# A change to a kernel

A Trainium2 kernel in raw Bass. Each change is traced through the code before it is run; then its result is given, and at the end why.

## The inputs

From the reference program:

~~~python
D_MODEL = 1024
BATCH = 1
SEQ = 256
DEPTH = 2
CTX_LEN = 256
GRID_W = 64
N_MOD = 6
CONV_DIM = 512
CONV_K = 31
MLA_HEADS = 8
Q_LORA = 384
KV_LORA = 256
QK_NOPE = 64
QK_ROPE = 32
V_HEAD = 64
QK_HEAD = QK_NOPE + QK_ROPE
AXIS_PAIRS = QK_ROPE // 4
ROPE_THETA = 10000.0
SOFTMAX_SCALE = 1.0 / math.sqrt(QK_HEAD)
Q_BLOCK = 128
GMLP_DIM = 512
GMLP_GROUPS = 8
GMLP_GROUP_DIM = GMLP_DIM // GMLP_GROUPS
CHUNK = 128
N_BRANCH = 3
COL_Q = 2 * CONV_DIM
COL_KV = COL_Q + Q_LORA
COL_KR = COL_KV + KV_LORA
COL_GM = COL_KR + QK_ROPE
COL_GATE = COL_GM + 2 * GMLP_DIM
IN_DIM = COL_GATE + N_BRANCH * D_MODEL
D_FF = 2816
N_EXPERTS = 8
TOP_K = 2
D_FF_EXPERT = 3584
MOE_BLOCK = 128
N_DENSE_LAYERS = (DEPTH + 1) // 2
N_MOE_LAYERS = DEPTH // 2
RMS_EPS = 1e-6
LN_EPS = 1e-5
kernel_name = "hybrid_conv_mla_gmlp_moe_dit"
~~~

The reference program's inputs, by name, type and shape:

~~~text
x: float32 [1, 256, 1024]
c: float32 [1, 1024]
ctx: float32 [1, 256, 1024]
c_ctx: float32 [1024]
w_mod: float32 [2, 1024, 6144]
b_mod: float32 [2, 6144]
norm_g: float32 [2, 4, 1024]
w_in: float32 [2, 1024, 5792]
b_gate: float32 [2, 3072]
conv_dw: float32 [2, 31, 512]
conv_db: float32 [2, 512]
conv_ln_g: float32 [2, 512]
conv_ln_b: float32 [2, 512]
w_conv_out: float32 [2, 512, 1024]
q_norm_g: float32 [2, 384]
w_uq: float32 [2, 384, 768]
kv_norm_g: float32 [2, 256]
w_ukv: float32 [2, 256, 1024]
w_attn_out: float32 [2, 512, 1024]
gmlp_ln_g: float32 [2, 512]
gmlp_ln_b: float32 [2, 512]
w_spatial: float32 [2, 8, 128, 128]
b_spatial: float32 [2, 8, 128]
w_gmlp_out: float32 [2, 512, 1024]
w_out: float32 [2, 1024, 1024]
ffn_w13: float32 [1, 1024, 5632]
ffn_w2: float32 [1, 2816, 1024]
router_w: float32 [1, 1024, 8]
moe_w13: float32 [1, 8, 1024, 7168]
moe_w2: float32 [1, 8, 3584, 1024]
~~~

## The kernel

This version passes the check below. Parts that the changes do not touch are left out, as marked.

~~~python
from contextlib import ExitStack
import numpy as np
import concourse.bass as bass
from concourse import mybir
F32 = mybir.dt.float32
F32R = mybir.dt.float32r
I32 = mybir.dt.int32
U32 = mybir.dt.uint32
ACT = mybir.ActivationFunctionType
ALU = mybir.AluOpType
AX = mybir.AxisListType
P = 128
D = 1024
KD = D // P
LAT = 256
TOK = 512
LAYERS = 2
HEADS = 8
QK_HEAD = 96
NOPE = 64
VH = 64
CONV = 512
TAPS = 31
PAD = TAPS // 2
GATES = 3
FF = 2816
FF_TILES = FF // P
FF_GROUPS = (8, 8, 6)
EXPERTS = 8
FFE = 3584
SLOTS = 128
CH = 1024
RAW = 4
SPLIT = 3
TAPS_CA = (5, 5, 5, 5)
TAPS_UNIT = (2, 3)
TAPS_GV = 5
SCALE = QK_HEAD ** -0.5
RMS_EPS = 1e-6
LN_EPS = 1e-5
PARAMS = (("b_mod", 48), ("norm_g", 32), ("b_gate", 24), ("conv_dw", 4 * TAPS), ("conv_db", 4),
          ("conv_ln_g", 4), ("conv_ln_b", 4), ("q_norm_g", 3), ("kv_norm_g", 2), ("gmlp_ln_g", 4),
          ("gmlp_ln_b", 4))
PCOL = {}
NPAR = 0
# ... lines 46 to 48 left out
NB = 7
HN = FFE // NB
KQ = HN // P
STEPS = []
for _q in range(1, NB + 1):
    STEPS += [("a", _q, 0), ("turn", _q - 1, 0)]
    if _q == 1:
        STEPS.append(("scatter", 0, 0))
    STEPS.append(("g", _q, 0))
    if _q == 1:
        STEPS.append(("scatter", 0, 1))
    STEPS += [("w2", _q - 1, 0), ("w2", _q - 1, 1)]
STEPS.insert(STEPS.index(("a", NB - 1, 0)), ("gather", 0, 0))
def parts_of(kind):
    return {"a": 2, "g": 2, "w2": 1}.get(kind, 0)
ECHUNKS = [(*_s, _p) for _s in STEPS for _p in range(parts_of(_s[0]))]
EPRE = 4
EFIRST = ECHUNKS.index(("a", NB, 0, 0))
ECH = KD // 2 * HN
EN = 6 * NB
ERAW = 6
ESPLIT = 6
BLOCKS_MIN, BLOCKS_MAX = 4, 11
BLOCKS = BLOCKS_MAX + 1
RC = 468
VECS = 6
MOD_START = 2 * KD
MOD_A = 3
MOD_B = 8
MODS = [(L, g, k) for L in range(LAYERS) for g in range(VECS) for k in range(KD)]
MOD_COL = 256
# ... lines 80 to 126 left out
CHUNK, ACC, PART = plan()
XLO_0 = 8 + 5 + 4 + 4 + 8 + 8 + FF_TILES
SQ_ALL = 2 * (KD + 5 + 4 + 4 + KD + KD) + KD
def stored(c):
    return (c - EFIRST) % EN
class Counts:
    def __init__(self):
        self.n = {}
    def next(self, s, k=1):
        self.n[s] = self.n.get(s, 0) + k
        return self.n[s]
def build(nc, A, out):
    with ExitStack() as ctx:
        at = [16512]
        def place(name, shape, dt, where=None):
            size = 4 * int(np.prod(shape[1:]))
            if where is None:
                where = at[0]
                at[0] += (size + 31) // 32 * 32
            return nc.alloc_sbuf_tensor_at(name, shape, dt, offset=where)
        def sem(name):
            return ctx.enter_context(nc.semaphore(name))
# ... lines 149 to 197 left out
        UPW = 4 * 2 * (LAT + 2 * PAD) * 4
# ... lines 199 to 206 left out
        V = place("V", [P, 4, HEADS * VH], F32, w1 + 16384)
# ... lines 208 to 228 left out
        ah_at = base + 4 * CH * (RAW + 2 * SPLIT)
        assert ring_a[4] + 4 * ECH <= ah_at and u0 == ah_at + 4 * 4 * ECH
        eraw = [place(f"eraw{i}", [P, ECH], F32, w) for i, w in
                enumerate([ah_at + 4 * ECH * i for i in range(4)] + ring_c[7:9])]
# ... lines 233 to 240 left out
        at[0] = ring_a[4] + 4 * ECH + 4 * HN
        rw = place("rw", [P, KD, EXPERTS], F32)
        rrp = place("rrp", [P, 2, BLOCKS], F32)
        wtp = place("wtp", [P, 2, BLOCKS + 1], F32)
        ids_f = place("ids_f", [P, BLOCKS], F32)
        ids_i = place("ids_i", [P, BLOCKS], I32)
        niter_i = place("niter_i", [P, 1], I32)
        assert at[0] <= ah_at, (at[0], ah_at)
        U = rc[:, 0:128]
        tri = rc[:, 128:400].rearrange("p (b c) -> p b c", b=17)
        eid16, thr16, roff16 = rc[:, 400:416], rc[:, 416:432], rc[:, 432:448]
        blk, idx8 = rc[:, 448:448 + BLOCKS], rc[:, 460:468]
        at[0] = ring_c[8] + 4 * ECH
# ... lines 254 to 274 left out
        before = place("before", [P, 17], F32)
# ... lines 276 to 283 left out
        S = place("S", [P, 2, SLOTS], F32, wsT_at)
# ... lines 285 to 288 left out
        def ftok(t, k, nk=1):
            return hres[:, k:k + nk, LAT + t * P:LAT + (t + 1) * P]
        ps = [ctx.enter_context(nc.psum_tensor(f"bank{i}", [P, 512], F32)) for i in range(8)]
        acc_bank = ps[0:2]
        STAT, MISC = ps[2], ps[3]
        sc_bank = ps[4:6]
        TB = ps[6]
# ... lines 296 to 348 left out
        e_lo = sem("e_lo")
        e_used = sem("e_used")
# ... lines 351 to 359 left out
        niter_ready = sem("niter_ready")
# ... lines 361 to 371 left out
        y_hi = sem("y_hi")
        y_lo = sem("y_lo")
        sct_psum = sem("sct_psum")
# ... lines 375 to 378 left out
        def p_(L, name, i=0, n=1):
            c = PCOL[name] + i
            return par[L][:, c:c + n]
        def streams(n):
            return [(0, LAT, 0)] + ([(LAT, TOK, 1)] if n == TOK else [])
        def live(L):
            return TOK if L < LAYERS - 1 else LAT
        def mod_bank(v):
            return (STAT if 2 <= v < VECS else sc_bank[v % 2])[:, 0:256]
        def column_bank(v):
            return STAT if 2 <= v < VECS else MISC
        UNITS = {L: [(j, h, t) for j in range(4) for h in range(2) for t in range(live(L) // P)]
                 for L in range(LAYERS)}
        def pair_units(L):
            return len(UNITS[L]) // 4
        def query_pair(L, s):
            j, r = divmod(s + 3, pair_units(L))
            if s == 0:
                return 0
            return j if r == 0 and 1 <= j < 4 else None
        def output_pair(L, s):
            j, r = divmod(s - 3, pair_units(L))
            return j - 1 if r == 0 and 1 <= j <= 4 else None
        def qT_of(j):
            return qT2 if j % 2 else qT
        def keys_of(t):
            return (0, TOK) if t < 2 else (LAT, TOK)
        def taken(eng, key):
            a = ACC[key]
            eng.wait_ge(acc_free[a % 2], a // 2 + 1)
# ... lines 409 to 411 left out
        def _(sp):
# ... lines 413 to 416 left out
            for i in range(MOD_START):
                sp.dma_start(mod_s[i][:], A["mod"][i]).then_inc(mods_landed[i], 16)
                if i == KD:
                    for L in range(LAYERS):
                        sp.dma_start(par[L][:], A["par"][L]).then_inc(par_landed, 16)
            def fetch(expert, c, place_):
                sp.dma_start(eraw[place_ % ERAW][:], expert[:, c].rearrange("a p n -> (a p) n")
                             ).then_inc(raw_e[place_ % ERAW], 16)
            def fetch_first(i):
                fetch(A["moe"][0:1], stored(i + (EFIRST if i < EPRE else -EPRE)), i)
            total = len(CHUNK)
            for c in range(total):
# ... lines 429 to 438 left out
                for L in range(LAYERS):
                    if c == CHUNK[("gv", L, 2)]:
                        sp.wait_ge(sc_ready, sum(len(UNITS[i]) for i in range(L + 1)))
                        sp.dma_start(wsT[:], A["wsT"][L]).then_inc(layer_landed, 16)
                        sp.dma_start(bsp[:], A["bsp"][L]).then_inc(layer_landed, 16)
# ... lines 444 to 447 left out
            sp.wait_ge(ft_in, KD)
            for i in range(4, EPRE + ERAW):
                if i >= ERAW:
                    sp.wait_ge(e_lo, i - ERAW + 1)
                fetch_first(i)
            sp.wait_ge(niter_ready, 1)
            n_iter = sp.value_load(niter_i[0:1, 0:1], min_val=BLOCKS_MIN, max_val=BLOCKS_MAX)
            with sp.Fori(0, n_iter) as it:
                this = sp.value_load(ids_i[0:1, bass.ds(it, 1)], min_val=0, max_val=EXPERTS - 1)
                following = sp.value_load(ids_i[0:1, bass.ds(it + 1, 1)], min_val=0, max_val=EXPERTS - 1)
                for c in range(EN):
                    sp.wait_ge(e_lo, it * EN + (EPRE + c + 1))
                    m = c + ERAW
                    of_next = m >= EN or ECHUNKS[m][1] == NB and ECHUNKS[m][0] != "w2"
                    fetch(A["moe"][bass.ds(following if of_next else this, 1)], stored(m), EPRE + m)
            sp.wait_ge(e_lo, n_iter * EN + (EPRE + ERAW))
            for half in range(2):
                sp.wait_ge(fin_ready, KD // 2 * (half + 1))
                ks = slice(KD // 2 * half, KD // 2 * (half + 1))
                sp.dma_start(out[:, ks, :], hres[:, ks, 0:LAT]).then_inc(out_landed, 16)
            sp.wait_ge(out_landed, 32)
        @block.gpsimd
        def _(pool):
# ... lines 471 to 474 left out
            for i in range(VECS * KD):
# ... lines 476 to 479 left out
                pool.dma_start(mod_b[i % MOD_B][:], A["mod"][VECS * KD + i]).then_inc(modb_landed[i % MOD_B], 16)
            pool.wait_ge(chunk_used, len(CHUNK))
            pool.memset(macc[:], 0.0)
            pool.memset(yh[:].bitcast(F32), 0.0)
            pool.memset(yl[:].bitcast(F32), 0.0).then_inc(y_lo, 1)
        @block.tensor
        def _(pe):
            n = Counts()
            def mm3(dst, wh, wl, xh, xl, first, last):
                pe.matmul(dst, wh, xh, start=first, stop=False, skip_group_check=True)
                pe.matmul(dst, wh, xl, start=False, stop=False, skip_group_check=True)
                return pe.matmul(dst, wl, xh, start=False, stop=last, skip_group_check=True)
            def weights(key):
                c = CHUNK[key]
                pe.wait_ge(w_lo, c + 1)
                return whi[c % SPLIT], wlo[c % SPLIT]
            def bank(key):
                a = ACC[key]
                if a >= 2:
                    pe.wait_ge(acc_free[a % 2], a // 2)
                return acc_bank[a % 2]
            def column_tile(key, xh, xl, nk, ntok, off=0, acc=None, wait_x=None, signal=chunk_used):
                wh, wl = weights(key)
                b = bank(acc or key)
                for k in range(nk):
                    if wait_x is not None:
                        pe.wait_ge(x_lo, wait_x[k])
                    cols = slice(off + k * P, off + (k + 1) * P)
                    mm = mm3(b[:, 0:ntok], wh[:, cols], wl[:, cols], xh[:, k, 0:ntok], xl[:, k, 0:ntok],
                             k == 0, k == nk - 1)
                mm.then_inc(signal, 1)
            def stat_bank():
                if n.n.get(sumsq_psum):
                    pe.wait_ge(std_ready, n.n[sumsq_psum])
            def sum_squares(nk, src, ntok):
                stat_bank()
                for k in range(nk):
                    pe.wait_ge(sq_ready, n.next(sq_ready))
                    mm = pe.matmul(STAT[:, 0:ntok], ones[:], src(k), start=(k == 0), stop=(k == nk - 1))
                mm.then_inc(sumsq_psum, 1)
                n.next(sumsq_psum)
# ... lines 521 to 541 left out
            def turn_rows(v):
                pe.wait_ge(mod_rows, v + 1)
                for h in range(2):
                    c0 = MOD_COL + 16 * (v % VECS) + 8 * h
                    mm = pe.matmul(column_bank(v)[:, c0:c0 + 8], modrow[v % 2][:, h * P:(h + 1) * P], sel8[:],
                                   start=True, stop=True, skip_group_check=True)
                mm.then_inc(modcol_done, 1)
# ... lines 549 to 608 left out
                def queries(j):
                    wh, wl = weights(("uq", L, j))
                    for hh_ in range(2):
                        b = bank(("uq", L, j, hh_))
                        for k in range(3):
                            cols = slice((k * 2 + hh_) * P, (k * 2 + hh_ + 1) * P)
                            mm = mm3(b[:, 0:nq], wh[:, cols], wl[:, cols], cnh[:, 2 + k, 0:nq],
                                     cnl[:, 2 + k, 0:nq], k == 0, k == 2)
                        mm.then_inc(chunk_used if hh_ else part, 1)
                def scores(u):
                    j, h, t = units[u]
                    if (h, t) == (0, 0):
                        taken(pe, ("uv", L, 3))
                        taken(pe, ("uq", L, j, 0))
                        taken(pe, ("uq", L, j, 1))
                    if base_u + u >= 2:
                        pe.wait_ge(exp_ready, base_u + u - 1)
                    lo, hi = keys_of(t)
                    pe.matmul(sc_bank[u % 2][:, 0:hi - lo], qT_of(j)[:, h, t * P:(t + 1) * P],
                              kT[:, 2 * j + h, lo:hi], start=True, stop=True).then_inc(sc_ready, 1)
                def turn(u):
                    lo, hi = keys_of(units[u][2])
                    pe.wait_ge(exp_ready, base_u + u + 1)
                    if base_u + u:
                        pe.wait_ge(pt_ready, base_u + u)
                    for i in range((hi - lo) // P):
                        mm = pe.transpose(TB[:, i * P:(i + 1) * P], pr[:, u % 2, i * P:(i + 1) * P], ident[:])
                    mm.then_inc(pt_psum, 1)
                def values(u):
                    j, h, t = units[u]
                    lo, hi = keys_of(t)
                    nk = (hi - lo) // P
                    pe.wait_ge(pt_ready, base_u + u + 1)
                    if base_u + u >= 2:
                        pe.wait_ge(o_ready, base_u + u - 1)
                    for i in range(nk):
                        mm = pe.matmul(o_bank[u % 2][:, 0:VH], pT[:, u % 2, i * P:(i + 1) * P],
                                       V[:, lo // P + i, (2 * j + h) * VH:(2 * j + h + 1) * VH],
                                       start=(i == 0), stop=(i == nk - 1))
                    mm.then_inc(o_psum, 1)
                def outputs(j):
                    pe.wait_ge(o_ready, base_u + (j + 1) * pair_units(L))
                    b = bank(("ot", L, j))
                    for t in range(nq // P):
                        mm = pe.transpose(b[:, t * P:(t + 1) * P], otok[:, t, :], ident[:])
                    mm.then_inc(ot_psum, 1)
# ... lines 655 to 808 left out
            pe.wait_ge(ft_ready, 4)
            def gather():
                for half in range(2):
                    for i in range(4):
                        k = 4 * half + i
                        for t in range(2):
                            mm = pe.matmul(ps[6 + half][:, i * P:(i + 1) * P], ftok(t, k)[:, 0, :],
                                           S[:, t, :], start=(t == 0), stop=(t == 1), skip_group_check=True)
                    mm.then_inc(g_psum, 1)
            def product13(which, it, c, count):
                if count is not None:
                    pe.wait_ge((silu_done, h_done)[which], count)
                for k in range(KD):
                    if k % 4 == 0:
                        pe.wait_ge(e_lo, it * EN + (c + k // 4 + 1))
                    wh, wl = ehi[(c + k // 4) % ESPLIT], elo[(c + k // 4) % ESPLIT]
                    cols = slice(k % 4 * HN, (k % 4 + 1) * HN)
                    mm = mm3(acc_bank[which][:, 0:HN], xgh[:, k, :], xgl[:, k, :], wh[:, cols], wl[:, cols],
                             k == 0, k == KD - 1)
                    if k % 4 == 3:
                        mm.then_inc(e_used, 1)
            def turn_slots():
                for t in range(2):
                    mm = pe.transpose(MISC[:, t * P:(t + 1) * P], S[:, t, :], ident[:])
                mm.then_inc(st_psum, 1)
            pe.wait_ge(s_ready, 1)
            gather()
            turn_slots()
            pe.wait_ge(xg_lo, 2)
            product13(0, 0, 0, None)
            product13(1, 0, 2, None)
            pe.wait_ge(niter_ready, 1)
            n_iter = pe.value_load(niter_i[0:1, 0:1], min_val=BLOCKS_MIN, max_val=BLOCKS_MAX)
            def scatter(it, last):
                pe.wait_ge(y_lo, it * 2 + 1)
                for m in (3,) if last else range(3):
                    half, t = m // 2, m % 2
                    b = ps[5 + m % 3]
                    if last:
                        pe.wait_ge(sct_done, it * 4 + 1)
                    cols = slice(half * 512, half * 512 + 512)
                    pe.matmul(b[:], STr[:, t, :], yh[:, cols], start=True, stop=False, skip_group_check=True)
                    pe.matmul(b[:], STr[:, t, :], yl[:, cols], start=False, stop=True,
                              skip_group_check=True).then_inc(sct_psum, 1)
            with pe.Fori(0, n_iter) as it:
                c = EPRE
                for kind, q, half in STEPS:
                    if kind == "scatter":
                        scatter(it, half)
                        if half:
                            turn_slots()
                    elif kind == "gather":
                        pe.wait_ge(s_ready, it + 2)
                        pe.wait_ge(sct_done, it * 4 + 4)
                        gather()
                    elif kind == "turn":
                        pe.wait_ge(h_done, it * NB + (q + 1))
                        for i in range(KQ):
                            mm = pe.transpose(ps[4][:, i * P:(i + 1) * P], hq[:, i * P:(i + 1) * P], ident[:])
                        mm.then_inc(hT_psum, 1)
                    elif kind == "w2":
                        if half == 0:
                            pe.wait_ge(hT_lo, it * NB + (q + 1))
                        elif q == 0:
                            pe.wait_ge(st_ready, it + 2)
                        pe.wait_ge(e_lo, it * EN + (c + 1))
                        wh, wl = ehi[c % ESPLIT], elo[c % ESPLIT]
                        for k in range(KQ):
                            cols = slice(k * 512, (k + 1) * 512)
                            mm = mm3((STAT, MISC)[half][:], hTh[:, k, :], hTl[:, k, :], wh[:, cols], wl[:, cols],
                                     q == 0 and k == 0, q == NB - 1 and k == KQ - 1)
                        mm.then_inc(e_used, 1)
                    else:
                        if (kind, q) == ("a", NB):
                            pe.wait_ge(xg_lo, it * 2 + 4)
                        product13(("a", "g").index(kind), it, c, it * NB + q)
                    c += parts_of(kind)
            scatter(n_iter, 0)
            scatter(n_iter, 1)
            pe.wait_ge(rdiag_ready, 1)
            for pair in range(4):
                for i in range(2):
                    k = 2 * pair + i
                    for t in range(2):
# ... lines 893 to 897 left out
        def _(act):
            n = Counts()
            hi_done = [0]
            def round_to(c_last):
                while hi_done[0] <= min(c_last, len(CHUNK) - 1):
                    c = hi_done[0]
                    act.wait_ge(raw_landed[c % RAW], 16 * (c // RAW + 1))
                    if c >= SPLIT:
                        act.wait_ge(chunk_used, c - SPLIT + 1)
                    nc.scalar.copy(whi[c % SPLIT][:], raw[c % RAW][:]).then_inc(w_hi, 1)
                    hi_done[0] += 1
            def chain(ins):
                ins.then_inc(act_chain, 1)
                act.wait_ge(act_chain, n.next(act_chain))
            def await_acc(key, chunk=None):
                round_to(CHUNK[chunk or key] + 2)
                act.wait_ge(chunk_used, CHUNK[chunk or key] + 1)
                return acc_bank[ACC[key] % 2], acc_free[ACC[key] % 2]
            def await_part(key, chunk):
                round_to(CHUNK[chunk] + 1)
                act.wait_ge(part, PART[key] + 1)
                return acc_bank[ACC[key] % 2], acc_free[ACC[key] % 2]
            def root(ntok, inv_n, which):
                act.wait_ge(sumsq_psum, n.next(sumsq_psum))
                nc.scalar.activation(std[:, 0:ntok], STAT[:, 0:ntok], ACT.Sqrt, bias=eps[:, which:which + 1],
                                     scale=inv_n).then_inc(std_ready, 1)
            def affine_hi(which, ntok, dst, chunks_at=()):
                for k in range(KD):
                    if k in chunks_at:
                        round_to(hi_done[0])
                    for lo, hi, s in streams(ntok):
                        act.wait_ge(norm_t, n.next(norm_t))
                        nc.scalar.activation(dst[:, k, lo:hi], t16[:, k, lo:hi], ACT.Identity,
                                             bias=modT[:, s, 24 * which + k:24 * which + k + 1]).then_inc(x_hi, 1)
            def pre_squares():
                for k in range(KD):
                    nc.scalar.activation(t16[:, k, :], hres[:, k, :], ACT.Square).then_inc(sq_ready, 1)
            def round_e(it, c):
                act.wait_ge(raw_e[c % ERAW], (it * (EN // ERAW) + (c // ERAW + 1)) * 16)
                if not (isinstance(it, int) and c < ESPLIT):
                    act.wait_ge(e_used, it * EN + (c - ESPLIT + 1))
                nc.scalar.copy(ehi[c % ESPLIT][:], eraw[c % ERAW][:]).then_inc(e_hi, 1)
            def copy_rows(v):
                act.wait_ge(mod_used, KD * (v + 1))
                if v >= 2:
                    act.wait_ge(modcol_done, v - 1)
                nc.scalar.copy(modrow[v % 2][:], mod_bank(v)).then_inc(mod_rows, 1)
# ... lines 945 to 965 left out
                def low_rank(t, name, ntok):
                    b, free = await_acc((name, L))
                    nc.scalar.copy(c32[:, t, 0:ntok], b[:, 0:ntok]).then_inc(free, 1)
                    act.wait_ge(free, ACC[(name, L)] // 2 + 1)
                    nc.scalar.activation(sq5[:, t, 0:ntok], c32[:, t, 0:ntok], ACT.Square).then_inc(sq_ready, 1)
# ... lines 971 to 976 left out
                def low_norm(tiles, ntok, g_name):
                    for t in tiles:
                        act.wait_ge(norm_t, n.next(norm_t))
                        nc.scalar.copy(cnh[:, t, 0:ntok], sq5[:, t, 0:ntok]).then_inc(x_hi, 1)
# ... lines 981 to 1009 left out
                def take_queries(j):
                    for hh_ in range(2):
                        key = ("uq", L, j, hh_)
                        b, free = (await_acc if hh_ else await_part)(key, ("uq", L, j))
                        if nq == TOK:
                            nc.scalar.copy(qT_of(j)[64:96, hh_, LAT:TOK], b[64:96, LAT:TOK])
                        nc.scalar.copy(qT_of(j)[0:64, hh_, 0:nq], b[0:64, 0:nq]).then_inc(sig_ready, 1)
# ... lines 1017 to 1151 left out
            def copy_gathered(k):
                for half in range(2):
                    act.wait_ge(g_psum, k + (half + 1))
                    nc.scalar.copy(xgh[:, 4 * half:4 * half + 4, :],
                                   ps[6 + half][:].rearrange("p (k s) -> p k s", k=4)).then_inc(xg_hi, 1)
            def copy_slots(k):
                act.wait_ge(st_psum, k)
                nc.scalar.copy(STr[:], MISC[:, 0:2 * P].rearrange("p (t s) -> p t s", t=2)).then_inc(st_ready, 1)
            def silu(it, c, count):
                act.wait_ge(e_used, it * EN + (c + 2))
                if count is not None:
                    act.wait_ge(h_done, count)
                nc.scalar.activation(sact[:], acc_bank[0][:, 0:HN], ACT.Silu).then_inc(silu_done, 1)
            act.wait_ge(e_exp, 1)
            nc.scalar.activation(ew[:, 2:4], ew[:, 0:2], ACT.Exp).then_inc(e_exp, 1)
            for c in range(2, 4):
                round_e(0, c)
            copy_gathered(0)
            copy_slots(1)
            for c in range(4, ESPLIT + 1):
                round_e(0, c)
            silu(0, 0, None)
            for c in range(ESPLIT + 1, ESPLIT + EPRE):
                round_e(0, c)
            act.wait_ge(niter_ready, 1)
            n_iter = act.value_load(niter_i[0:1, 0:1], min_val=BLOCKS_MIN, max_val=BLOCKS_MAX)
            with act.Fori(0, n_iter) as it:
                c = EPRE
                for kind, q, half in STEPS:
                    if (kind, half) == ("scatter", 1):
                        copy_slots(it + 2)
                    elif kind == "turn":
                        act.wait_ge(hT_psum, it * NB + (q + 1))
                        nc.scalar.copy(hTh[:], ps[4][:].rearrange("p (k s) -> p k s", k=KQ)).then_inc(hT_hi, 1)
                    elif kind == "w2":
                        round_e(it, c + ESPLIT)
                        if q == NB - 1:
                            act.wait_ge(sct_psum, it * 4 + 4)
                            nc.scalar.copy(yh[:, half * 512:half * 512 + 512], (STAT, MISC)[half][:]
                                           ).then_inc(y_hi, 1)
                    elif kind in ("a", "g"):
                        round_e(it, c + ESPLIT)
                        if kind == "a":
                            silu(it, c, it * NB + q)
                        if (kind, q) == ("g", NB - 1):
                            act.wait_ge(e_used, it * EN + (c + 2))
                            copy_gathered(it * 2 + 2)
                        round_e(it, c + ESPLIT + 1)
                    c += parts_of(kind)
            for t in range(2):
                act.wait_ge(sct_done, n_iter * 4 + 4)
                nc.scalar.activation(msq[:], macc[:, t, :], ACT.Square, accum_out=fin_sq[:, t:t + 1]
                                     ).then_inc(sq_ready, 1)
                act.wait_ge(sq_ready, SQ_ALL + t + 1)
            nc.scalar.activation(std[:, 0:2], fin_sq[:], ACT.Sqrt, bias=eps[:, 0:1], scale=1.0 / D
                                 ).then_inc(std_ready, 1)
        @block.vector
        def _(dve):
# ... lines 1210 to 1212 left out
            def rest_to(c_last):
                while lo_done[0] <= min(c_last, len(CHUNK) - 1):
                    c = lo_done[0]
                    dve.wait_ge(w_hi, c + 1)
                    dve.tensor_tensor(wlo[c % SPLIT][:], raw[c % RAW][:], whi[c % SPLIT][:].bitcast(F32),
                                      ALU.subtract).then_inc(w_lo, 1)
                    lo_done[0] += 1
            def chain(ins):
                ins.then_inc(dve_chain, 1)
                dve.wait_ge(dve_chain, n.next(dve_chain))
            def await_acc(key, chunk=None):
                rest_to(CHUNK[chunk or key] + 2)
                dve.wait_ge(chunk_used, CHUNK[chunk or key] + 1)
                return acc_bank[ACC[key] % 2], acc_free[ACC[key] % 2]
            def await_part(key, chunk):
                rest_to(CHUNK[chunk] + 1)
                dve.wait_ge(part, PART[key] + 1)
                return acc_bank[ACC[key] % 2], acc_free[ACC[key] % 2]
            def invert(ntok):
                dve.wait_ge(std_ready, n.next(std_ready))
                chain(dve.reciprocal(rstd[:, 0:ntok], std[:, 0:ntok]))
            def lo_of(dst, x, hi_part):
                dve.wait_ge(x_hi, n.next(x_hi))
                dve.tensor_tensor(dst, x, hi_part.bitcast(F32), ALU.subtract).then_inc(x_lo, 1)
            def modulated(which, ntok, dst_h, dst_l, chunks_at=()):
                sts = streams(ntok)
# ... lines 1239 to 1255 left out
            def residual(which, ntok, y):
                for k in range(KD):
                    chain(dve.tensor_tensor(y[:, k, 0:ntok], y[:, k, 0:ntok], rstd[:, 0:ntok], ALU.mult))
                    sts = streams(ntok)
                    for i, (lo, hi, s) in enumerate(sts):
                        ins = dve.scalar_tensor_tensor(hres[:, k, lo:hi], y[:, k, lo:hi],
                                                       modc[:, 2 * which + 1, s, k:k + 1], hres[:, k, lo:hi],
                                                       ALU.mult, ALU.add)
                        if i == len(sts) - 1:
                            ins.then_inc(res_ready, 1)
# ... lines 1266 to 1303 left out
            for L in range(LAYERS):
# ... lines 1305 to 1327 left out
                def low_norm(tiles, ntok, name):
                    invert(ntok)
                    for i, t in enumerate(tiles):
                        dve.scalar_tensor_tensor(sq5[:, t, 0:ntok], c32[:, t, 0:ntok], p_(L, name, i),
                                                 rstd[:, 0:ntok], ALU.mult, ALU.mult).then_inc(norm_t, 1)
                    dve.wait_ge(norm_t, n.next(norm_t, len(tiles)))
                    for i, t in enumerate(tiles):
                        lo_of(cnl[:, t, 0:ntok], sq5[:, t, 0:ntok], cnh[:, t, 0:ntok])
# ... lines 1336 to 1355 left out
                def turn_queries(j):
                    for hh_ in range(2):
                        key = ("uq", L, j, hh_)
                        b, free = (await_acc if hh_ else await_part)(key, ("uq", L, j))
                        dve.wait_ge(sig_ready, n.next(sig_ready))
                        chain(dve.tensor_tensor(rstd[64:96, 0:LAT], b[96:128, 0:LAT], rope[96:128, :], ALU.mult))
                        chain(dve.tensor_tensor(rstd[64:96, LAT:TOK], b[64:96, 0:LAT], rope[64:96, :], ALU.mult))
                        dve.tensor_tensor(qT_of(j)[64:96, hh_, 0:LAT], rstd[64:96, 0:LAT], rstd[64:96, LAT:TOK],
                                          ALU.add).then_inc(free, 1)
                        taken(dve, key)
                for s in range(len(units) + 4):
# ... lines 1367 to 1383 left out
                    if out_j is not None:
                        dve.wait_ge(x_hi, n.next(x_hi))
                        a = ACC[("ot", L, out_j)]
                        dve.tensor_tensor(ol[:, out_j, 0:nq], acc_bank[a % 2][:, 0:nq],
                                          oh[:, out_j, 0:nq].bitcast(F32), ALU.subtract).then_inc(acc_free[a % 2], 1)
                    if s and query_pair(L, s) is not None:
                        turn_queries(query_pair(L, s))
# ... lines 1391 to 1395 left out
                def centre(x):
                    chain(dve.tensor_scalar(rstd[:, 0:nq], STAT[:, 0:nq], 1.0 / CONV, None, ALU.mult))
                    for i in range(4):
                        dve.tensor_tensor(x[:, i, 0:nq], x[:, i, 0:nq], rstd[:, 0:nq], ALU.subtract).then_inc(sub_ready, 1)
                    dve.wait_ge(sub_ready, n.next(sub_ready, 4))
                rest_to(CHUNK[("gu", L, 0)] + 2)
# ... lines 1402 to 1482 left out
            dve.wait_ge(const_landed, 16 * (n_const + 3))
            def rest_e(it, c):
                dve.wait_ge(e_hi, it * EN + (c + 1))
                dve.tensor_tensor(elo[c % ESPLIT][:], eraw[c % ERAW][:], ehi[c % ESPLIT][:].bitcast(F32),
                                  ALU.subtract).then_inc(e_lo, 1)
            def rest_gathered(k):
                for half in range(2):
                    dve.wait_ge(xg_hi, k + (half + 1))
                    dve.tensor_tensor(xgl[:, 4 * half:4 * half + 4, :],
                                      ps[6 + half][:].rearrange("p (k s) -> p k s", k=4),
                                      xgh[:, 4 * half:4 * half + 4, :].bitcast(F32), ALU.subtract).then_inc(xg_lo, 1)
            def hidden(it, c, q):
                dve.wait_ge(e_used, it * EN + (c + 2))
                dve.wait_ge(silu_done, it * NB + (q + 1))
                dve.tensor_tensor(hq[:], acc_bank[1][:], sact[:], ALU.mult).then_inc(h_done, 1)
            def slots_of(x, col):
                dve.tensor_scalar(S[:, 0, :], iota[:], x[:, 0, col], None, ALU.is_equal)
                dve.tensor_scalar(S[:, 1, :], iota[:], x[:, 1, col], None, ALU.is_equal).then_inc(s_ready, 1)
            def per_token(x):
                return x.rearrange("p (o c) -> p o c", o=1).broadcast_to([P, 2, 8])
# ... lines 1503 to 1513 left out
            dve.tensor_tensor(ew[:, 0:2].rearrange("p (t o) -> p t o", o=1), top[:, :, 1:2], top[:, :, 0:1],
                              ALU.subtract).then_inc(e_exp, 1)
            dve.wait_ge(rank_psum, 1)
            chain(dve.scalar_tensor_tensor(rr[:], STAT[:, 0:16].rearrange("p (t e) -> p t e", t=2), 1.0, mask[:],
                                           ALU.add, ALU.mult))
            slots_of(rr, slice(0, 1))
            rest_e(0, 1)
            rest_gathered(0)
            rest_e(0, 2)
            def per_block(x):
                return x.rearrange("p (o c) -> p o c", o=1).broadcast_to([P, BLOCKS, 16])
            chain(dve.tensor_tensor(valid[:], STAT[:, 16:24].rearrange("p (o e) -> p o e", o=1).broadcast_to([P, 2, 8]),
                                    thr16.rearrange("p (r e) -> p r e", r=2), ALU.is_gt))
            chain(dve.tensor_tensor(prod17[:], tri, valid[:].rearrange("p (o r) e -> p o (r e)", o=1).broadcast_to(
                [P, 17, 16]), ALU.mult))
            chain(dve.tensor_reduce(before[:], prod17[:], AX.X, ALU.add))
            chain(dve.scalar_tensor_tensor(bsel[:], valid[:].rearrange("p r e -> p (r e)"), -100.0, before[:, 0:16],
                                           ALU.mult, ALU.add))
            chain(dve.tensor_tensor(choose[:], per_block(bsel[:]),
                                    blk.rearrange("p (b o) -> p b o", o=1).broadcast_to([P, BLOCKS, 16]),
                                    ALU.is_equal))
            chain(dve.tensor_tensor(prod[:, 0], choose[:], per_block(eid16), ALU.mult))
            chain(dve.tensor_reduce(ids_f[:], prod[:, 0], AX.X, ALU.add))
            chain(dve.tensor_copy(ids_i[:], ids_f[:]))
            dve.tensor_copy(niter_i[:], before[:, 16:17]).then_inc(niter_ready, 1)
            dve.wait_ge(niter_ready, 1)
            def of_blocks(dst, src16):
                chain(dve.tensor_tensor(
                    prod[:], choose[:].rearrange("p (o b) c -> p o b c", o=1).broadcast_to([P, 2, BLOCKS, 16]),
                    src16.rearrange("p t (o r) e -> p t o (r e)", o=1).broadcast_to([P, 2, BLOCKS, 16]), ALU.mult))
                chain(dve.tensor_reduce(dst, prod[:], AX.X, ALU.add))
            chain(dve.tensor_tensor(rr16[:], rr[:].rearrange("p t (o e) -> p t o e", o=1).broadcast_to([P, 2, 2, 8]),
                                    roff16.rearrange("p (o r e) -> p o r e", o=1, r=2).broadcast_to([P, 2, 2, 8]),
                                    ALU.subtract))
            of_blocks(rrp[:], rr16[:])
            rest_e(0, 3)
            rest_e(0, 4)
            rest_e(0, 5)
            n_iter = dve.value_load(niter_i[0:1, 0:1], min_val=BLOCKS_MIN, max_val=BLOCKS_MAX)
            dve.wait_ge(e_exp, 2)
            chain(dve.tensor_scalar(ew[:, 4:6], ew[:, 2:4], 1.0, None, ALU.add))
            chain(dve.reciprocal(ew[:, 6:8], ew[:, 4:6]))
            chain(dve.tensor_tensor(ew[:, 4:6], ew[:, 2:4], ew[:, 6:8], ALU.mult))
            def of_tokens(x):
                return x.rearrange("p (t o) -> p t o", o=1).broadcast_to([P, 2, 8])
            chain(dve.tensor_tensor(oh1[:], oh1[:], of_tokens(ew[:, 6:8]), ALU.mult))
# ... lines 1560 to 1563 left out
            of_blocks(wtp[:, :, 1:], wt16[:])
            for c in range(ESPLIT, ESPLIT + EPRE - 1):
                rest_e(0, c)
            hidden(0, 2, 0)
            rest_e(0, ESPLIT + EPRE - 1)
            def add_rows(it, last):
                for m in (3,) if last else range(3):
                    t, cols = m % 2, slice(m // 2 * 512, m // 2 * 512 + 512)
                    dve.wait_ge(sct_psum, it * 4 + (m + 1))
                    dve.scalar_tensor_tensor(macc[:, t, cols], ps[5 + m % 3][:], wtp[:, t, bass.ds(it, 1)],
                                             macc[:, t, cols], ALU.mult, ALU.add).then_inc(sct_done, 1)
            with dve.Fori(0, n_iter) as it:
                c = EPRE
                for kind, q, half in STEPS:
                    if kind == "scatter":
                        add_rows(it, half)
                        if half:
                            dve.wait_ge(st_ready, it + 2)
                            slots_of(rrp, bass.ds(it + 1, 1))
                    elif kind == "turn":
                        dve.wait_ge(hT_hi, it * NB + (q + 1))
                        dve.tensor_tensor(hTl[:], ps[4][:].rearrange("p (k s) -> p k s", s=P),
                                          hTh[:].bitcast(F32), ALU.subtract).then_inc(hT_lo, 1)
                    elif kind == "w2":
                        rest_e(it, c + ESPLIT)
                        if q == NB - 1:
                            dve.wait_ge(y_hi, it * 2 + (half + 1))
                            cols = slice(half * 512, half * 512 + 512)
                            dve.tensor_tensor(yl[:, cols], (STAT, MISC)[half][:], yh[:, cols].bitcast(F32),
                                              ALU.subtract).then_inc(y_lo, 1)
                    elif kind in ("a", "g"):
                        rest_e(it, c + ESPLIT)
                        if kind == "g":
                            hidden(it, c, q)
                        if (kind, q) == ("g", NB - 1):
                            rest_gathered(it * 2 + 2)
                        rest_e(it, c + ESPLIT + 1)
                    c += parts_of(kind)
            add_rows(n_iter, 0)
            add_rows(n_iter, 1)
            dve.wait_ge(std_ready, n.next(std_ready))
            chain(dve.reciprocal(rcol[:], std[:, 0:2]))
            for t in range(2):
                ins = dve.tensor_scalar(rdiag[:, t, :], ident[:], rcol[:, t:t + 1], None, ALU.mult)
            ins.then_inc(rdiag_ready, 1)
# ... lines 1609 to 1613 left out
COL_Q = 2 * CONV
COL_KV = COL_Q + 384
COL_KR = COL_KV + 256
COL_GM = COL_KR + 32
COL_GATE = COL_GM + 1024
SWAP = [8 * (i // 8 ^ 1) + i % 8 for i in range(32)]
def tiles(w):
    k, n = w.shape[0] // P, w.shape[1]
    w = w.reshape(k, P, n).transpose(1, 0, 2).reshape(P, k * n)
    if k * n < CH:
        w = np.concatenate([w, w[:, :CH - k * n]], axis=1)
    return w
def dense_chunk(a, key):
    kind, L = key[0], key[1]
    w_in = a["w_in"]
    col = {"kv0": COL_KV, "kv1": COL_KV + P, "q0": COL_Q, "q1": COL_Q + P, "q2": COL_Q + 2 * P}
    if kind in col:
# ... lines 1631 to 1634 left out
    if kind in ("ca", "cg", "gu", "gv"):
        c = {"ca": 0, "cg": CONV, "gu": COL_GM, "gv": COL_GM + CONV}[kind] + key[2] * P
        return tiles(w_in[L, :, c:c + P])
    if kind in ("uk", "uv"):
# ... lines 1639 to 1653 left out
    if kind in ("fa", "fg"):
# ... lines 1655 to 1658 left out
def expert_chunks(a):
    w13 = a["moe_w13"][0].reshape(EXPERTS, 2, KD // 2, P, 2, NB, HN)
    w2 = a["moe_w2"][0].reshape(EXPERTS, NB, KQ, P, 2, 512)
    out = np.empty((EXPERTS, EN, P, ECH), np.float32)
    for c, (kind, q, half, p) in enumerate(ECHUNKS):
        w = w2[:, q, :, :, half] if kind == "w2" else w13[:, p, :, :, "ag".index(kind), q % NB]
        out[:, stored(c)] = w.transpose(0, 2, 1, 3).reshape(EXPERTS, P, ECH)
    return out
def rotations():
    inv = np.float32(10000.0) ** (-np.arange(8, dtype=np.float32) / np.float32(8))
    t = np.arange(LAT)
    row, col = (t // 64).astype(np.float32), (t % 64).astype(np.float32)
    ang = np.concatenate([inv[:, None] * row] * 2 + [inv[:, None] * col] * 2, axis=0)
    sign = np.where(np.arange(32) // 8 % 2 == 0, -1.0, 1.0)[:, None]
    out = np.zeros((P, LAT), np.float32)
    out[64:96] = np.cos(ang)
    out[96:128] = np.sin(ang) * sign
    return out
def kernel(**inputs):
# ... lines 1678 to 1681 left out
    arrays = {
# ... lines 1683 to 1689 left out
        "rc": np.concatenate([np.triu(np.ones((P, P), np.float32), 1)] + [np.tile(x.astype(np.float32), (P, 1)) for x in (
            np.concatenate([np.tril(np.ones((16, 16)), -1).reshape(-1), np.ones(16)]), np.tile(np.arange(8), 2),
            np.concatenate([[-1], np.zeros(7), np.full(8, SLOTS)]), np.repeat([0, SLOTS], 8),
            np.arange(BLOCKS) - 100, np.arange(8))], axis=1),
        "iota": np.tile(np.arange(1, SLOTS + 1, dtype=np.float32), (P, 1)),
# ... lines 1695 to 1706 left out
    A = {k: nc.dram_tensor(f"in_{k}", v.shape, F32, kind="ExternalInput").ap() for k, v in arrays.items()}
    out = nc.dram_tensor("out_h", (P, KD, LAT), F32, kind="ExternalOutput").ap()
# ... lines 1709 to 1712 left out
~~~

## The check

Each version is built for the chip and then run in the instruction-level simulator with its race detector on. The run must end, and the outputs must be finite and agree with the reference within bounds. A version can fail by a data race, a semaphore race, a deadlock, NaN or inf, wrong values, a read of memory that it has not written, or a refusal by the build. The simulator fills memory that was never written with NaN and refuses most reads of bytes that still belong to an earlier tile.

## Change 1, to the kernel above

~~~diff
--- before.py
+++ after.py
@@ -62,10 +62,13 @@
 def parts_of(kind):
     return {"a": 2, "g": 2, "w2": 1}.get(kind, 0)
 ECHUNKS = [(*_s, _p) for _s in STEPS for _p in range(parts_of(_s[0]))]
+LAST_STEPS = [_s for _s in STEPS if _s[0] != "gather" and not (_s[0] in ("a", "g") and _s[1] == NB)]
+LAST_CHUNKS = [(*_s, _p) for _s in LAST_STEPS for _p in range(parts_of(_s[0]))]
 EPRE = 4
 EFIRST = ECHUNKS.index(("a", NB, 0, 0))
 ECH = KD // 2 * HN
 EN = 6 * NB
+EN_LAST = len(LAST_CHUNKS)
 ERAW = 6
 ESPLIT = 6
 BLOCKS_MIN, BLOCKS_MAX = 4, 11
@@ -244,7 +247,7 @@
         wtp = place("wtp", [P, 2, BLOCKS + 1], F32)
         ids_f = place("ids_f", [P, BLOCKS], F32)
         ids_i = place("ids_i", [P, BLOCKS], I32)
-        niter_i = place("niter_i", [P, 1], I32)
+        niter_i = place("niter_i", [P, 2], I32)
         assert at[0] <= ah_at, (at[0], ah_at)
         U = rc[:, 0:128]
         tri = rc[:, 128:400].rearrange("p (b c) -> p b c", b=17)
@@ -451,8 +454,8 @@
                     sp.wait_ge(e_lo, i - ERAW + 1)
                 fetch_first(i)
             sp.wait_ge(niter_ready, 1)
-            n_iter = sp.value_load(niter_i[0:1, 0:1], min_val=BLOCKS_MIN, max_val=BLOCKS_MAX)
-            with sp.Fori(0, n_iter) as it:
+            n_last = sp.value_load(niter_i[0:1, 1:2], min_val=BLOCKS_MIN - 1, max_val=BLOCKS_MAX - 1)
+            with sp.Fori(0, n_last) as it:
                 this = sp.value_load(ids_i[0:1, bass.ds(it, 1)], min_val=0, max_val=EXPERTS - 1)
                 following = sp.value_load(ids_i[0:1, bass.ds(it + 1, 1)], min_val=0, max_val=EXPERTS - 1)
                 for c in range(EN):
@@ -460,7 +463,11 @@
                     m = c + ERAW
                     of_next = m >= EN or ECHUNKS[m][1] == NB and ECHUNKS[m][0] != "w2"
                     fetch(A["moe"][bass.ds(following if of_next else this, 1)], stored(m), EPRE + m)
-            sp.wait_ge(e_lo, n_iter * EN + (EPRE + ERAW))
+            this = sp.value_load(ids_i[0:1, bass.ds(n_last, 1)], min_val=0, max_val=EXPERTS - 1)
+            for m in range(ERAW, EN_LAST):
+                sp.wait_ge(e_lo, n_last * EN + (EPRE + m - ERAW + 1))
+                fetch(A["moe"][bass.ds(this, 1)], stored(ECHUNKS.index(LAST_CHUNKS[m])), EPRE + m)
+            sp.wait_ge(e_lo, n_last * EN + (EPRE + EN_LAST))
             for half in range(2):
                 sp.wait_ge(fin_ready, KD // 2 * (half + 1))
                 ks = slice(KD // 2 * half, KD // 2 * (half + 1))
@@ -839,6 +846,7 @@
             product13(1, 0, 2, None)
             pe.wait_ge(niter_ready, 1)
             n_iter = pe.value_load(niter_i[0:1, 0:1], min_val=BLOCKS_MIN, max_val=BLOCKS_MAX)
+            n_last = pe.value_load(niter_i[0:1, 1:2], min_val=BLOCKS_MIN - 1, max_val=BLOCKS_MAX - 1)
             def scatter(it, last):
                 pe.wait_ge(y_lo, it * 2 + 1)
                 for m in (3,) if last else range(3):
@@ -850,9 +858,9 @@
                     pe.matmul(b[:], STr[:, t, :], yh[:, cols], start=True, stop=False, skip_group_check=True)
                     pe.matmul(b[:], STr[:, t, :], yl[:, cols], start=False, stop=True,
                               skip_group_check=True).then_inc(sct_psum, 1)
-            with pe.Fori(0, n_iter) as it:
+            def iteration(it, steps):
                 c = EPRE
-                for kind, q, half in STEPS:
+                for kind, q, half in steps:
                     if kind == "scatter":
                         scatter(it, half)
                         if half:
@@ -883,6 +891,9 @@
                             pe.wait_ge(xg_lo, it * 2 + 4)
                         product13(("a", "g").index(kind), it, c, it * NB + q)
                     c += parts_of(kind)
+            with pe.Fori(0, n_last) as it:
+                iteration(it, STEPS)
+            iteration(n_last, LAST_STEPS)
             scatter(n_iter, 0)
             scatter(n_iter, 1)
             pe.wait_ge(rdiag_ready, 1)
@@ -1175,29 +1186,37 @@
                 round_e(0, c)
             act.wait_ge(niter_ready, 1)
             n_iter = act.value_load(niter_i[0:1, 0:1], min_val=BLOCKS_MIN, max_val=BLOCKS_MAX)
-            with act.Fori(0, n_iter) as it:
+            n_last = act.value_load(niter_i[0:1, 1:2], min_val=BLOCKS_MIN - 1, max_val=BLOCKS_MAX - 1)
+            def round_next(it, c, steps):
+                if steps is STEPS or c < EPRE + EN_LAST:
+                    round_e(it, c)
+            def iteration(it, steps):
                 c = EPRE
-                for kind, q, half in STEPS:
+                for kind, q, half in steps:
                     if (kind, half) == ("scatter", 1):
                         copy_slots(it + 2)
                     elif kind == "turn":
                         act.wait_ge(hT_psum, it * NB + (q + 1))
                         nc.scalar.copy(hTh[:], ps[4][:].rearrange("p (k s) -> p k s", k=KQ)).then_inc(hT_hi, 1)
                     elif kind == "w2":
-                        round_e(it, c + ESPLIT)
+                        round_next(it, c + ESPLIT, steps)
                         if q == NB - 1:
+                            act.wait_ge(e_used, it * EN + (c + 1))
                             act.wait_ge(sct_psum, it * 4 + 4)
                             nc.scalar.copy(yh[:, half * 512:half * 512 + 512], (STAT, MISC)[half][:]
                                            ).then_inc(y_hi, 1)
                     elif kind in ("a", "g"):
-                        round_e(it, c + ESPLIT)
+                        round_next(it, c + ESPLIT, steps)
                         if kind == "a":
                             silu(it, c, it * NB + q)
-                        if (kind, q) == ("g", NB - 1):
+                        if (kind, q) == ("g", NB - 1) and steps is STEPS:
                             act.wait_ge(e_used, it * EN + (c + 2))
                             copy_gathered(it * 2 + 2)
-                        round_e(it, c + ESPLIT + 1)
+                        round_next(it, c + ESPLIT + 1, steps)
                     c += parts_of(kind)
+            with act.Fori(0, n_last) as it:
+                iteration(it, STEPS)
+            iteration(n_last, LAST_STEPS)
             for t in range(2):
                 act.wait_ge(sct_done, n_iter * 4 + 4)
                 nc.scalar.activation(msq[:], macc[:, t, :], ACT.Square, accum_out=fin_sq[:, t:t + 1]
@@ -1535,7 +1554,8 @@
             chain(dve.tensor_tensor(prod[:, 0], choose[:], per_block(eid16), ALU.mult))
             chain(dve.tensor_reduce(ids_f[:], prod[:, 0], AX.X, ALU.add))
             chain(dve.tensor_copy(ids_i[:], ids_f[:]))
-            dve.tensor_copy(niter_i[:], before[:, 16:17]).then_inc(niter_ready, 1)
+            chain(dve.tensor_copy(niter_i[:, 0:1], before[:, 16:17]))
+            dve.tensor_scalar(niter_i[:, 1:2], before[:, 16:17], 1.0, None, ALU.subtract).then_inc(niter_ready, 1)
             dve.wait_ge(niter_ready, 1)
             def of_blocks(dst, src16):
                 chain(dve.tensor_tensor(
@@ -1550,6 +1570,7 @@
             rest_e(0, 4)
             rest_e(0, 5)
             n_iter = dve.value_load(niter_i[0:1, 0:1], min_val=BLOCKS_MIN, max_val=BLOCKS_MAX)
+            n_last = dve.value_load(niter_i[0:1, 1:2], min_val=BLOCKS_MIN - 1, max_val=BLOCKS_MAX - 1)
             dve.wait_ge(e_exp, 2)
             chain(dve.tensor_scalar(ew[:, 4:6], ew[:, 2:4], 1.0, None, ALU.add))
             chain(dve.reciprocal(ew[:, 6:8], ew[:, 4:6]))
@@ -1572,12 +1593,15 @@
                     dve.wait_ge(sct_psum, it * 4 + (m + 1))
                     dve.scalar_tensor_tensor(macc[:, t, cols], ps[5 + m % 3][:], wtp[:, t, bass.ds(it, 1)],
                                              macc[:, t, cols], ALU.mult, ALU.add).then_inc(sct_done, 1)
-            with dve.Fori(0, n_iter) as it:
+            def rest_next(it, c, steps):
+                if steps is STEPS or c < EPRE + EN_LAST:
+                    rest_e(it, c)
+            def iteration(it, steps):
                 c = EPRE
-                for kind, q, half in STEPS:
+                for kind, q, half in steps:
                     if kind == "scatter":
                         add_rows(it, half)
-                        if half:
+                        if half and steps is STEPS:
                             dve.wait_ge(st_ready, it + 2)
                             slots_of(rrp, bass.ds(it + 1, 1))
                     elif kind == "turn":
@@ -1585,20 +1609,23 @@
                         dve.tensor_tensor(hTl[:], ps[4][:].rearrange("p (k s) -> p k s", s=P),
                                           hTh[:].bitcast(F32), ALU.subtract).then_inc(hT_lo, 1)
                     elif kind == "w2":
-                        rest_e(it, c + ESPLIT)
+                        rest_next(it, c + ESPLIT, steps)
                         if q == NB - 1:
                             dve.wait_ge(y_hi, it * 2 + (half + 1))
                             cols = slice(half * 512, half * 512 + 512)
                             dve.tensor_tensor(yl[:, cols], (STAT, MISC)[half][:], yh[:, cols].bitcast(F32),
                                               ALU.subtract).then_inc(y_lo, 1)
                     elif kind in ("a", "g"):
-                        rest_e(it, c + ESPLIT)
+                        rest_next(it, c + ESPLIT, steps)
                         if kind == "g":
                             hidden(it, c, q)
-                        if (kind, q) == ("g", NB - 1):
+                        if (kind, q) == ("g", NB - 1) and steps is STEPS:
                             rest_gathered(it * 2 + 2)
-                        rest_e(it, c + ESPLIT + 1)
+                        rest_next(it, c + ESPLIT + 1, steps)
                     c += parts_of(kind)
+            with dve.Fori(0, n_last) as it:
+                iteration(it, STEPS)
+            iteration(n_last, LAST_STEPS)
             add_rows(n_iter, 0)
             add_rows(n_iter, 1)
             dve.wait_ge(std_ready, n.next(std_ready))
~~~

### Trace

1. The hunks in diff order:
   - `LAST_STEPS`, `LAST_CHUNKS` and `EN_LAST` are new step and chunk tables.
   - `niter_i` grows to `[P, 2]`.
   - SP: the loop runs to `n_last`. A tail fetches into `eraw` on `raw_e`, and the closing `e_lo` wait changes.
   - PE: `n_last` is loaded, and the body becomes `iteration`, run in the loop and once more with `LAST_STEPS` (`ehi`/`elo`, STAT, MISC, banks 0, 1, 4 to 7).
   - ACT: the same split, with `round_next`, a new `e_used` wait before the `yh` copy, and no gather copy in the tail.
   - DVE: `niter_i` is written in two columns, `n_last` is loaded, and the same split is made with `rest_next`. The tail has no `slots_of` and no `rest_gathered`.

2. Tables. With `NB = 7`, each q contributes a(2), g(2), w2(1), w2(1), so `EN = 42` and `EFIRST = 36`. `LAST_STEPS` drops the gather, a7 and g7. `LAST_CHUNKS` is therefore entries 0..35 unchanged, then ("w2",6,0,0) at 36 and ("w2",6,1,0) at 37, so `EN_LAST = 38`. `ECHUNKS.index` maps those two to 40 and 41, and `stored` gives 4 and 5. `expert_chunks` puts w2 with q=6 at exactly those positions.

3. Does `niter_i` still fit, and who writes it? The size goes from 4 to 8 bytes, and `place` rounds either to 32, so nothing moves. Column 0 comes from a chained `tensor_copy`. Column 1 comes from `tensor_scalar(... 1.0, None, ALU.subtract)`, an SBUF fp32 read with an int32 SBUF write, incrementing `niter_ready`. Column 0 is complete before column 1 is issued, because `chain` waits. Every `value_load` follows `wait_ge(niter_ready, 1)`. The values lie in 3..10, matching the new limits. fp32 holds them exactly.

4. SP counts. The prelude fetches places 0..9, which are four prelude chunks plus m=0..5. Loop trip `it` fetches m=6..47 at places 10..51. The final loop trip ends with m=42..47 for `following`, which is `ids_i[n_last]`. The tail needs places 10..41, m=6..37, and fetches exactly `range(ERAW, EN_LAST)`. First tail fetch: m=6, slot 10%6=4, wait `e_lo >= 42*n_last + 5`, the release of place 4. Middle: m=20, place 24, slot 0, wait 19, the release of place 18. Last: m=37, place 41, slot 5, wait 36, the release of place 35. The expert is `this = ids_i[n_last]`, an index of at most 10 in 12 columns. The loop would also use the current expert for entries 40 and 41, since their q is 6.

5. Rounding. In the tail `c` runs 4..41. `round_next` and `rest_next` test `c < 42`, so chunks 10..41 are processed. At a6, c=34: `round_e` handles 40, waiting `raw_e[4] >= 16*(7*n_last + 7)`. Places 4, 10, 16, 22, 28, 34 and 40 are seven loads of that slot, so the value is met. Chunk 41 follows. At g6 (c=36) the candidates 42 and 43 are skipped. The last `e_lo` is 42*n_last + 42, and SP's closing wait is `EPRE + EN_LAST = 42`. No wait for an unfetched chunk remains.

6. PE tail. The products consume chunks 4..39 up to w2(5,1), then w2(6,0) waits `e_lo` 42n+41 and w2(6,1) waits 42n+42. `e_used` ends at 42n+42. Turn 6 waits `h_done >= 7n+7`. `hidden` gives 1 in the prelude and one more at each g, so g6 gives 7n+7. It needs `silu_done >= 7n+7`, which a6 gives, and `e_used >= 42n+38`, which g6 gives. `hT_psum`, `hT_hi` and `hT_lo` each gain seven per pass through turns 0..6. Both pairs of count-dependent waits close without a7 or g7.

7. Turn 6 now follows w2(5,1) directly. Could bank 4 or `hTh` be overwritten early? Bank 4's last reader is the `hTl` subtraction of turn 5, and w2(5,0) waited for that `hT_lo`. ACT overwrites `hTh` after `hT_psum`, incremented by a transpose issued after w2(5,1). The Trainium skill, in TensorE: Matmul & The Clock Gate, states that matmuls start and complete in program order, so those reads are over. `hTl` is written after `hT_hi`, which is later still.

8. The skipped `round_e` used to carry ACT's proof that w2(6,*) had finished. Does the tail read STAT too early? The added `act.wait_ge(e_used, it * EN + (c + 1))` gives 42n+41 at c=40, the increment of w2(6,0), and 42n+42 at c=41 for MISC. In a loop trip c=44 gives 45, the same chunk that `round_e` already awaited. DVE reads the banks only after `y_hi`, so it inherits this.

9. The removed gather carried `pe.wait_ge(sct_done, it * 4 + 4)`. `scatter(n_iter, 0)` writes banks 5, 6 and 7 with no `sct_done` wait of its own. DVE must have finished reading them in `add_rows(n_last, 0)` and `add_rows(n_last, 1)`. What orders that? The scatter waits `y_lo >= 2*n_iter + 1`. Pool gives 1 and each trip gives 2, so this value is reached only by the w2(6,1) subtraction in the tail. That DVE instruction stands after both `add_rows` calls in a strict FIFO queue. Its operand also depends on ACT's wait `sct_psum >= 4n+4`, but only the first read of `add_rows` is behind it. The start of a held instruction needs earlier ones finished, but FIFO issue alone is weaker, so another link is sought.

10. Further links for step 9: after `add_rows(n_last, 1)`, DVE issues many instructions with blocking waits, such as `hTl` for turns 1..6, each of which needs a PE result gated on `h_done` or `hT_lo`. The skill page VectorE: DVE Perf Modes says the pipeline flush keeps the next held operation until the pipe empties, and one intervening operation removes the stale read after write. Dozens intervene here. The detector is shown to accept a later increment as covering an earlier same-engine write in `slots_of`, where only the second half increments `s_ready`. The gap is therefore closed by the `y_lo` wait.

11. Slots. In the tail PE still runs `turn_slots()` on `S`, which holds block n_last from the previous trip's `slots_of`. ACT's `copy_slots(n_last + 2)` matches `st_psum` n_last+2, and w2(0,1) waits `st_ready` n_last+2. Nobody rewrites `S`. `STr` then holds block n_last when `scatter(n_iter, ...)` runs, with `wtp` column n_iter at most 11 of 13. The `s_ready`, `g_psum`, `xg_hi` and `xg_lo` waits in the tail are all removed together: PE's gather, ACT's `copy_gathered`, DVE's `rest_gathered` and PE's wait at a7.

12. `xgh`/`xgl` for the tail's a1..g6 were written in trip n_last-1 and awaited there by `xg_lo >= 2*(n_last-1)+4`. Their earlier a7/g7 chunks for block n_last were also computed in that trip, so the tail begins with valid `hq`.

13. Final output: PE waits `rdiag_ready`, DVE waits `std_ready`, ACT waits `sct_done >= 4*n_iter + 4`. The tail's four additions and the last four reach that value. The final matmul banks and the placement of `msq` are left out; both are reached only after that chain, so no verdict rests on them.

14. Weighing. The counts match on all four engines, and only unused work is removed. The riskiest new access is PE's final scatter into banks 5 to 7 without the gather's `sct_done` wait; `pe.wait_ge(y_lo, it * 2 + 1)` closes it. The smaller exposure is builder treatment of register expressions outside the loop, and `n_iter` was already used in that way. A pass is forecast.

Verdict before the run: it passes the check (chance of passing: 89 in 100).

### Result

The version passed the check. It also gave the right result on a Trainium2 chip.

## Why change 1 passed

A near version failed with a data race:

~~~text
PsumBankConflict: PSUM bank conflict (core 0): PE WRITE(bank2) and the earlier Activation READ(bank2) both use PSUM bank 2, partitions 0-31, and nothing orders them: the earlier instruction is Activation instruction #1351 and engine PE is only synchronized with Activation instructions through #1350.
Prior Instruction I-12783 : ACT TensorCopy wait:S[sct_psum]>=R[Activation_tmp_12780] out=[dt.float32r@yh_198_set:[[1024, 128], [1, 512]]] in=[dt.float32@bank2_set:[[512, 128], [1, 512]]]  update:S[y_hi]++1
[cut]
~~~

From that version to this one:

~~~diff
--- before.py
+++ after.py
@@ -1202,4 +1202,5 @@
                         round_next(it, c + ESPLIT, steps)
                         if q == NB - 1:
+                            act.wait_ge(e_used, it * EN + (c + 1))
                             act.wait_ge(sct_psum, it * 4 + 4)
                             nc.scalar.copy(yh[:, half * 512:half * 512 + 512], (STAT, MISC)[half][:]
~~~

The weak place was ACT's read of STAT and MISC into `yh` in the peeled tail. Inside the loop, `round_e(it, c + ESPLIT)` waits for `e_used >= it * EN + (c + 1)`, the increment of that same w2 product, so ACT cannot read the bank before PE's last matmul.

In the tail, w2(6,0) has c=40 and w2(6,1) has c=41. `round_next` would need 46 or 47 to be below `EPRE + EN_LAST` = 42, so that wait disappears. The remaining wait, `sct_psum >= it * 4 + 4`, is met by the scatters early in the pass and says nothing about w2.

The added line `act.wait_ge(e_used, it * EN + (c + 1))` restores 42n+41 and 42n+42. The near version lacks only this line. Its message names the ACT copy into `yh` that reads bank2, which is STAT, waits only on `sct_psum`, and is unordered with a PE write of bank2.

The deciding rule comes from the code and the message: a wait dropped with skipped work must be replaced where nothing else orders the accesses that it ordered. The PSUM skill page adds that such an overlap of two engines on one bank and quadrant raises `PSUM_COLLISION` on the chip and can return wrong data. The near version on a chip is not run.

The trace in hindsight. Step 8 decided it: it found that the skipped `round_e` carried ACT's proof and that the added `e_used` wait gives 42n+41 and 42n+42. The pass settles the doubt of steps 9 and 10 for the simulator: banks 5 to 7 are covered by `y_lo` without the gather's `sct_done` wait. Step 10's remark that the detector accepts a later increment as cover was an inference from `slots_of`, not from a message. Step 13 left the final matmul banks and the placement of `msq` open, since those lines are left out. The chip run agrees with the outcome.

To carry over. When a final loop pass is peeled and its prefetch or rounding is skipped, list each wait the skipped work carried and check that every later PSUM read still waits on the matmul that fills its bank.
